# A change to a kernel

A Trainium2 kernel in raw Bass. Each change is traced through the code before it is run; then its result is given, and at the end why.

## The inputs

From the reference program:

~~~python
D_MODEL = 1024
BATCH = 1
SEQ = 512
DEPTH = 1
DEC_BATCH = 8
DEC_SEQ = 8
PAST_LEN = 4096
PAGE_SIZE = 128
CONV_WIDTH = 3
CONV_DIM = D_MODEL
GLA_HEADS = 4
GLA_DK = D_MODEL // 2 // GLA_HEADS
GLA_DV = D_MODEL // GLA_HEADS
GLA_RANK = 16
GLA_TAU = 16.0
GLA_CHUNK = 16
D_FF = 2816
EPS = 1e-6
IN_SIZES = (CONV_DIM, CONV_DIM, CONV_DIM,
            GLA_HEADS * GLA_DK, GLA_HEADS * GLA_DK, GLA_HEADS * GLA_DV, GLA_HEADS * GLA_DV, GLA_RANK,
            D_MODEL, D_MODEL)
IN_COLS = sum(IN_SIZES)
kernel_name = "hybrid_conv_gla_convffn_step"
_drawn_inputs = setup_inputs
def setup_inputs(seed: int = 0) -> dict:
    key = jax.random.key(seed)
    ks = jax.random.split(key, 32)
    nrm = jax.random.normal
    f32 = jnp.float32
    d = D_MODEL
    hk = GLA_HEADS * GLA_DK
    return {
        "x_prompt": nrm(ks[0], (BATCH, SEQ, d), f32),
        "x_sample": nrm(ks[1], (DEC_BATCH, DEC_SEQ, d), f32),
        "c_prompt": nrm(ks[2], (BATCH, d), f32),
        "c_sample": nrm(ks[3], (DEC_BATCH, d), f32),
        "state_conv_mix": nrm(ks[4], (DEPTH, DEC_BATCH, CONV_WIDTH - 1, CONV_DIM), f32),
        "state_gla": 0.3 * nrm(ks[5], (DEPTH, DEC_BATCH, GLA_HEADS, GLA_DK, GLA_DV), f32),
        "state_conv_ffn": nrm(ks[6], (DEPTH, DEC_BATCH, CONV_WIDTH - 1, D_FF), f32),
        "w_ada": 0.5 * d ** -0.5 * nrm(ks[7], (DEPTH, d, 6 * d), f32),
        "b_ada": 0.01 * nrm(ks[8], (DEPTH, 6 * d), f32),
        "norm_pre1": 1.0 + 0.1 * nrm(ks[9], (DEPTH, d), f32),
        "norm_post1": 1.0 + 0.1 * nrm(ks[10], (DEPTH, d), f32),
        "norm_pre2": 1.0 + 0.1 * nrm(ks[11], (DEPTH, d), f32),
        "norm_post2": 1.0 + 0.1 * nrm(ks[12], (DEPTH, d), f32),
        "w_in": d ** -0.5 * nrm(ks[13], (DEPTH, d, IN_COLS), f32),
        "conv_w": CONV_WIDTH ** -0.5 * nrm(ks[14], (DEPTH, CONV_WIDTH, CONV_DIM), f32),
        "conv_b": 0.01 * nrm(ks[15], (DEPTH, CONV_DIM), f32),
        "w_a2": GLA_RANK ** -0.5 * nrm(ks[16], (DEPTH, GLA_RANK, hk), f32),
        "b_a": 0.1 * nrm(ks[17], (DEPTH, hk), f32),
        "gla_norm": 1.0 + 0.1 * nrm(ks[18], (DEPTH, GLA_HEADS, GLA_DV), f32),
        "w_out": d ** -0.5 * nrm(ks[19], (DEPTH, d, d), f32),
        "w_up": d ** -0.5 * nrm(ks[20], (DEPTH, d, 2 * D_FF), f32),
        "ffn_conv_w": CONV_WIDTH ** -0.5 * nrm(ks[21], (DEPTH, CONV_WIDTH, D_FF), f32),
        "ffn_conv_b": 0.01 * nrm(ks[22], (DEPTH, D_FF), f32),
        "w_down": D_FF ** -0.5 * nrm(ks[23], (DEPTH, D_FF, d), f32),
    }
def setup_inputs(seed=0):
    import zlib
    import numpy as np
    out = dict(_drawn_inputs(seed))
    spreads = {}
    factors = {'conv_b': 45.381, 'gla_norm': 3.847, 'ffn_conv_b': 22.245}
    for name, (base, spread) in spreads.items():
        noise = np.random.default_rng([zlib.crc32(name.encode()), seed]).standard_normal(out[name].shape)
        drawn = base * np.exp(spread * noise) if base else spread * noise
        out[name] = __import__('jax').numpy.asarray(drawn.astype(out[name].dtype))
    for name, factor in factors.items():
        out[name] = (out[name] * factor).astype(out[name].dtype)
    return out
~~~

## The kernel

This version passes the check below. Parts that the changes do not touch are left out, as marked.

~~~python
import numpy as np
import concourse.bass as bass
from concourse import mybir
F32 = mybir.dt.float32
F32R = mybir.dt.float32r
I32 = mybir.dt.int32
ALU = mybir.AluOpType
ACT = mybir.ActivationFunctionType
P = 128
D = 1024
KT = D // P
SEQ = 512
NS, TS = 8, 8
T = SEQ + NS * TS
HALF = T // 2
TT = 5
ROWS = [P, P, P, P, NS * TS]
HEADS, DK, DV = 4, 128, 256
RANK = 16
FF = 2816
FT = FF // P
# ... lines 22 to 24 left out
EXT = 2 + SEQ + NS * (2 + TS)
# ... lines 26 to 28 left out
IN_Q, IN_K, IN_V = 3 * D, 3 * D + HEADS * DK, 3 * D + 2 * HEADS * DK
# ... lines 30 to 33 left out
TILE_K, TILE_Q, TILE_V = 0, HEADS, 2 * HEADS
TILE_C1 = TILE_V + 8
TILE_C2 = TILE_C1 + 4 * KT
TILE_WO = TILE_C2 + 2 * KT
# ... lines 38 to 42 left out
MIXED = (0, 1, 2, 4, 3)
# ... lines 44 to 50 left out
def layer_program(nc, a):
    base = 1152
    at = base
    def place(name, shape, dtype=F32, offset=None):
# ... lines 55 to 59 left out
        return nc.alloc_sbuf_tensor_at(name, shape, dtype, offset=offset)
    raw = [place(f"raw{i}", [P, 1024]) for i in range(2)]
    w_hi = [place(f"w_hi{i}", [P, 1024], F32R) for i in range(4)]
    w_lo = [place(f"w_lo{i}", [P, 1024], F32R) for i in range(4)]
    x_at = at
    x_tok = place("x_tok", [P, TT, D])
    v_tok = place("v_tok", [P, TT, D], offset=x_at)
    h_at = at
    h_hi = place("h_hi", [P, KT, T], F32R)
    h_lo = place("h_lo", [P, KT, T], F32R)
    g_at = at
    at += 106496
    ada_first = place("ada_first", [P, KT, 2 * D], offset=g_at)
# ... lines 73 to 75 left out
    suf = place("suf", [P, HEADS, T], offset=g_at + 27648)
# ... lines 77 to 81 left out
    h32 = place("h32", [P, KT, T], offset=g_at + 69632)
# ... lines 83 to 90 left out
    rows_ada0 = place("rows_ada0", [P, 512], offset=g_at + 96256)
# ... lines 92 to 121 left out
    rows_mix = place("rows_mix", [P, P], offset=t_at + 1536)
    rows_ff0 = place("rows_ff0", [P, 3, P], offset=t_at + 2048)
    w_lr = place("w_lr", [P, KT, 32], offset=t_at + 3584)
    w_a2 = place("w_a2", [P, HEADS * DK], offset=t_at + 4608)
    lr = place("lr", [P, HALF], offset=t_at + 6656)
# ... lines 127 to 130 left out
    prm = place("prm", [P, 124])
# ... lines 132 to 134 left out
    c_wide = place("c_wide", [P, KT, 32])
    fold_sum = place("fold_sum", [P, 64], offset=g_at + 66560)
    fold_all = place("fold_all", [P, 9])
    mix0 = place("mix0", [P, 16, KT])
    ff0 = place("ff0", [P, 16, FT])
    mod = place("mod", [P, 48, 9])
    ident = place("ident", [P, P])
    mask = place("mask", [P, 7, 64])
    own = place("own", [P, 7, 2])
    mul1 = place("mul1", [P, KT, 9])
# ... lines 145 to 158 left out
    bank = [nc.alloc_psum_tensor(f"pair{i}", [P, 2, 512], F32) for i in range(4)]
    def one_bank(b):
        return bank[b // 2][:, b % 2, :]
    B_ADA, PRE1, POST1, PRE2, POST2, CW, CB, B_A, GN = 0, 48, 56, 64, 72, 80, 104, 112, 116
    FW, FB = 0, 66
    sems = {}
    def S(name):
        if name not in sems:
            sems[name] = nc.alloc_semaphore(name)
        return sems[name]
    w_in, w_up, w_down, w_out, w_ada = (a[n][0] for n in ("w_in", "w_up", "w_down", "w_out", "w_ada"))
    def in_cols(c0):
        return w_in[:, c0:c0 + P].rearrange("(k p) c -> p k c", p=P)
    def spread(v, n):
        if len(v.shape) == 2:
            return v.rearrange("p (m o) -> p m o", o=1).to_broadcast([v.shape[0], v.shape[1], n])
        return v.rearrange("p k (m o) -> p k m o", o=1).to_broadcast([v.shape[0], v.shape[1], v.shape[2], n])
# ... lines 176 to 183 left out
    gated = [cv[:, 0:T], ext[:, 0:T]]
    def halves(buf):
        return buf.rearrange("p (a t) -> p a t", a=2)
    def out2(pair):
        return bank[pair][:, :, 0:HALF]
    def conv_pieces(pair, buf, first, s_step, s_skip):
        s_at = first + SEQ
        smp = buf[:, s_at:s_at + NS * s_step].rearrange("p (s w) -> p s w", w=s_step)[:, :, s_skip:s_skip + TS]
        return [
            (bank[pair][:, 0, 0:HALF], buf[:, first:first + HALF], 0, HALF),
            (bank[pair][:, 1, 0:SEQ - HALF], buf[:, first + HALF:first + SEQ], HALF, SEQ),
            (bank[pair][:, 1, SEQ - HALF:HALF].rearrange("p (s w) -> p s w", w=TS), smp, SEQ, T),
        ]
    def piece(buf, lo, hi):
        v = buf[:, lo:hi]
        return v.rearrange("p (s w) -> p s w", w=TS) if lo == SEQ else v
    def c1_pair(j, i):
# ... lines 201 to 213 stand in the diff
        landed_at.append((raw_name(n), so_far[raw_name(n)]))
# ... lines 215 to 222 stand in the diff
    def wo_pair(t):
        return (2 * t + 2) % 3
    def w_pair(n):
        slot = n % 4
        if TILE_WO <= n < TILE_UP:
            slot = WO_SLOT[n - TILE_WO]
            if slot is None:
                return wo_own[n - TILE_WO]
        return w_hi[slot], w_lo[slot]
# ... lines 232 to 235 left out
    def flat(pair):
        return bank[pair][:, :, :].rearrange("p a c -> p (a c)")
    items = []
    for lv, B in enumerate(LEVELS):
# ... lines 240 to 246 left out
        return sum(1 for it in items if it[0] <= lv)
# ... lines 248 to 255 left out
    def qd_exp(act, lv):
        B = LEVELS[lv]
# ... lines 258 to 266 left out
        act.activation(dst, src, ACT.Exp, scale=TAU_INV).then_inc(S("qd_exp"), 1)
# ... lines 268 to 322 left out
    def tails(dve, dst, name):
        dve.tensor_copy(dst[:, 0:2], ext[:, SEQ:SEQ + 2]).then_inc(S(name), 1)
        last = ext[:, S0E:EXT].rearrange("p (s w) -> p s w", w=TS + 2)[:, :, TS:TS + 2]
        dve.tensor_copy(dst[:, 2:18].rearrange("p (s w) -> p s w", w=2), last).then_inc(S(name), 1)
    def dve_level(dve, lv):
        B = LEVELS[lv]
        if B:
# ... lines 330 to 343 left out
            def side(buf, s, last=False):
# ... lines 345 to 354 left out
    def take_item(dve, i):
        lv, chunks = items[i]
        B = LEVELS[lv]
        src = one_bank(7)
# ... lines 359 to 403 left out
    def h2_views(t):
        m = ROWS[t]
        src = bank[3][:, :, :].rearrange("p a (k t) -> p (a k) t", t=P)[:, :, 0:m]
        dst = h2_32[:, :, 0:m]
        if t // 4 == 0:
            mul, add = (v.to_broadcast([P, KT, P]) for v in (mul2[:, :, 0:1], mod[:, 24:32, 0:1]))
        else:
            src = src.rearrange("p k (s t) -> p k s t", t=TS)
            dst = dst.rearrange("p k (s t) -> p k s t", t=TS)
            mul, add = (spread(v, TS) for v in (mul2[:, :, 1:9], mod[:, 24:32, 1:9]))
        return src, dst, mul, add
    def h2_scale(dve, x):
        src, dst, mul, _ = h2_views(MIXED[x])
# ... lines 417 to 421 left out
    def h2_shift(dve, x):
        _, dst, _, add = h2_views(MIXED[x])
        dve.wait_ge(S("h2_mul"), x + 1)
        dve.tensor_tensor(dst, dst, add, ALU.add).then_inc(S("h2_done"), 1)
    def h2_low(dve, x):
# ... lines 427 to 429 left out
        dve.tensor_tensor(h_lo[:, :, P * t:P * t + m], h2_32[:, :, 0:m], h_hi[:, :, P * t:P * t + m].bitcast(F32),
                          ALU.subtract).then_inc(S("h2_lo_done"), 1)
    with nc.Block() as block:
        @block.sync
        def _(sp):
            def load_raw(n, src):
                if raw_free(n) > 0:
                    sp.wait_ge(S("w_lo_done"), raw_free(n))
                dst = raw_tile(n)[:, :]
                if len(src.shape) == 3:
                    dst = dst.rearrange("p (k c) -> p k c", k=src.shape[1])
                if in_blocks(n) == 1:
                    sp.dma_start(dst, src).then_inc(S(raw_name(n)), 16)
                else:
                    for i in range(KT):
                        sp.dma_start(dst[:, i, :], src[:, i, :]).then_inc(S(raw_name(n)), 16)
# ... lines 446 to 449 left out
            def load_ada(x):
                if x >= 4:
                    sp.wait_ge(S("ada_mm"), (x - 4) // 2 + 1)
                c0 = 2 * D + 512 * (x // 4)
                sp.dma_start(k2(ada_raw[x % 4]), ada_v[x % 4, :, :, c0:c0 + 512]).then_inc(S(f"ada_raw_in{x % 4}"), 16)
            for t in (0, 1, NCH, 3, 2):
                src = a["x_sample"].rearrange("b t d -> (b t) d") if t == NCH else a["x_prompt"][0, P * t:P * t + P, :]
                sp.dma_start(x_tok[0:ROWS[t], t, :], src).then_inc(S(f"x_in{t}"), 16)
            small = []
            r = 0
            for name in ("b_ada", "norm_pre1", "norm_post1", "norm_pre2", "norm_post2"):
                n = a[name].shape[1] // P
                small.append((rows[r:r + n, :], a[name].rearrange("o (j p) -> (o j) p", p=P)))
                r += n
            small.append((rows[r:r + 24, :], a["conv_w"][0].rearrange("w (j p) -> (w j) p", p=P)))
            small.append((rows[r + 24:r + 32, :], a["conv_b"].rearrange("o (j p) -> (o j) p", p=P)))
            small.append((rows[r + 32:r + 36, :], a["b_a"].rearrange("o (j p) -> (o j) p", p=P)))
            small.append((rows[r + 36:r + 44, :], a["gla_norm"][0].rearrange("h (j p) -> (h j) p", p=P)))
            small.append((rows_ffn[0:66, :], a["ffn_conv_w"][0].rearrange("w (j p) -> (w j) p", p=P)))
            small.append((rows_ffn[66:88, :], a["ffn_conv_b"].rearrange("o (j p) -> (o j) p", p=P)))
            small.append((rows_mix[:, :], a["state_conv_mix"][0].rearrange("s w (j p) -> (s w j) p", p=P)))
            ffr = a["state_conv_ffn"][0].rearrange("s w (j p) -> (s w j) p", p=P)
# ... lines 472 to 493 stand in the diff
                load_raw(TILE_V + n, v_w[n % 4, :, :, 512 * (n // 4):512 * (n // 4) + 512])
                if n < 2:
                    load_c1(TILE_C1 + 2 + n)
                elif n < 6:
                    load_ada(n - 2)
            def load_c2(n):
                load_raw(TILE_C2 + n, in_cols((IN_R, IN_GB)[n % 2] + P * (n // 2)))
            for n in (TILE_C1, TILE_C1 + 1):
                load_c1(n)
            for i in range(4, 4 * KT):
                load_c1(TILE_C1 + i)
# ... lines 505 to 561 left out
            for x, t in enumerate(LAST):
                dst = a["y_prompt"][0, P * t:P * t + P, :] if t < NCH else a["y_sample"].rearrange("b t d -> (b t) d")
                for half in range(2):
                    cols = slice(512 * half, 512 * half + 512)
                    sp.wait_ge(S("y_out"), 2 * x + half + 1)
                    sp.dma_start(dst[:, cols], x_tok[0:ROWS[t], t, cols]).then_inc(S("out_stored"), 16)
# ... lines 568 to 572 left out
        def _(pool):
            pool.memset(ident[:, :], 0.0).then_inc(S("p_set"), 1)
# ... lines 575 to 589 left out
            pool.affine_select(out=sides, in_=sides, compare_op=ALU.is_ge, fill=0.0, base=0,
                               pattern=[[-72, 2], [-32, 2], [-2 * TS, 2]], channel_multiplier=1).then_inc(S("p_sel"), 1)
            pool.wait_ge(S("p_sel"), 8)
            pool.affine_select(out=sides, in_=sides, compare_op=ALU.is_ge, fill=0.0, base=TS - 1,
                               pattern=[[72, 2], [32, 2], [2 * TS, 2]], channel_multiplier=-1).then_inc(S("p_sel"), 1)
            pool.wait_ge(S("p_sel"), 9)
            pool.tensor_tensor(own[:, 4:6, :], own[:, 0:2, :], own[:, 2:4, :], ALU.add).then_inc(S("p_sel"), 1)
            pool.wait_ge(S("p_sel"), 10)
            pool.tensor_tensor(own[:, 6, :], own[:, 4, :], own[:, 5, :], ALU.add).then_inc(S("consts"), 1)
            def low(n, hi, lo, done):
                pool.wait_ge(S("w_hi_done"), done)
# ... lines 601 to 608 stand in the diff
                    low(r, w_hi[r][:, :], w_lo[r][:, :], g * 4 + (r + 1))
            with pool.Fori(TILE_C1 // 4, TILE_C2 // 4) as g:
                for r in range(4):
                    low(TILE_C1 + r, w_hi[r][:, :], w_lo[r][:, :], g * 4 + (r + 1))
            for r in range(4):
                low(TILE_C2 + r, w_hi[r][:, :], w_lo[r][:, :], TILE_C2 + r + 1)
            pool.wait_ge(S("decayed"), 2)
            pool.memset(q_own[:, :], 0.0).then_inc(S("p_set"), 1)
            pool.wait_ge(S("p_set"), 6)
            pool.wait_ge(S("back"), KT)
            for h in range(HEADS):
                if h == 0:
# ... lines 621 to 625 left out
                pool.tensor_tensor(k_own[:, :, :], k_tok[:, NCH, :].rearrange("p (o d) -> p o d", o=1)
                                   .to_broadcast([P, 2, DK]), spread(own[:, 6, :], DK), ALU.mult).then_inc(S("k_own"), 1)
                pool.tensor_copy(q_own[:, :].rearrange("p (s w) -> p s w", w=32 + TS)[:, :, 0:TS],
                                 q[:, h, SEQ:T].rearrange("p (s w) -> p s w", w=TS)).then_inc(S("q_own"), 1)
                for r in range(4 if h < HEADS - 1 else KT):
                    n = TILE_C2 + 4 * h + 4 + r
                    hi, lo = w_pair(n)
                    if n == TILE_WO + 1:
                        pool.wait_ge(S("w_lo_done"), TILE_WO)
# ... lines 635 to 641 left out
        def _(act):
            def high(n, turn=0):
                if isinstance(turn, int):
                    n, turn = n + 4 * turn, 0
                if n >= TILES:
                    return
                name, count = raw_landed(n)
                act.wait_ge(S(name), turn * 32 + count)
                dst = w_pair(n)[0][:, :]
                if not TILE_WO <= n < TILE_UP:
                    if n >= 4:
                        act.wait_ge(S("ring_free"), turn * 4 + (freed(n) - 4))
                elif WO_SLOT[n - TILE_WO] is not None:
                    act.wait_ge(S("ring_free"), TILE_C2 + 4 * (HEADS - 1) + WO_SLOT[n - TILE_WO] + 1)
                elif n == TILE_WO + 1:
                    act.wait_ge(S("w_lo_done"), TILE_WO - 1)
                elif n == TILE_WO + 5:
                    act.wait_ge(S("os_mm"), HEADS)
                    act.wait_ge(S("state_stored"), 16 * HEADS)
                    act.wait_ge(S("s_stored2"), 64)
                act.activation(dst, raw_tile(n)[:, :], ACT.Copy).then_inc(S("w_hi_done"), 1)
# ... lines 663 to 667 left out
            for x, t in enumerate((0, NCH, 2)):
                n = ROWS[t]
                act.wait_ge(S(f"x_in{t}"), 16)
                if x > 0:
                    act.wait_ge(S("x_sq"), x)
                act.activation(sq0[0:n, :], x_tok[0:n, t, :], ACT.Square, accum_out=st_x[0:n, 0, t:t + 1]) \
                   .then_inc(S("x_sq"), 1)
            act.wait_ge(S("x_sq"), 3)
            act.wait_ge(S("x_sq_odd"), 2)
            for n, t, w in ((P, 0, NCH), (NS * TS, NCH, 1)):
                act.activation(st_x[0:n, 1, t:t + w], st_x[0:n, 0, t:t + w], ACT.Sqrt, bias=eps[0:n, :],
                               scale=1.0 / D).then_inc(S("x_root"), 1)
# ... lines 680 to 702 stand in the diff
                high(n + 3)
                dst = (k if n < 4 else q)[:, n % 4, :]
# ... lines 705 to 713 stand in the diff
                    act.wait_ge(S("h_lo_done"), KT)
                    act.activation(h_smp_hl[:, :, 0:64], h_hi[:, :, SEQ:T].bitcast(F32), ACT.Copy).then_inc(S("stacked"), 1)
                    act.activation(h_smp_hl[:, :, 64:P], h_lo[:, :, SEQ:T].bitcast(F32), ACT.Copy).then_inc(S("stacked"), 1)
            act.wait_ge(S("z_abs"), 4)
            act.activation(suf[:, :, :], suf[:, :, :], ACT.Exp, scale=-1.0).then_inc(S("z_abs"), 1)
            act.wait_ge(S("z_abs"), 5)
            act.activation(suf[:, :, :], suf[:, :, :], ACT.Ln, bias=one[:, :]).then_inc(S("z_abs"), 1)
            for n in range(TILE_V, TILE_C1):
                high(n + 3)
                if n % 4 == 3:
                    for t in range(TT):
                        m, c = ROWS[t], (n - TILE_V) // 4
                        if t < TT - 1:
                            act.wait_ge(S("v_mm"), (TT - 1) * c + t + 1)
                        else:
                            act.wait_ge(S("ring_free"), n + 1)
                        src, cols = one_bank(V_BANK[c][t]), slice(512 * c, 512 * c + 512)
                        if t == NCH:
                            act.activation(v_tok[0:m, t, cols], src[64:P, :], ACT.Copy).then_inc(S("v_done"), 1)
                            act.activation(v_tok[64:P, t, cols], src[0:m, :], ACT.Copy).then_inc(S("v_done"), 1)
                        else:
                            act.activation(v_tok[:, t, cols], src[:, :], ACT.Copy).then_inc(S("v_done"), 1)
            for j in range(KT):
                n = TILE_C1 + 4 * j
                high(n + 3)
                act.wait_ge(S("ring_free"), n + 1)
                if j > 0:
                    act.wait_ge(S("u_done"), 3 * j)
                act.activation(halves(buf_a[:, :]), out2(c1_pair(j, 0)), ACT.Copy).then_inc(S("cg_done"), 1)
# ... lines 743 to 746 left out
                else:
                    act.wait_ge(S("level_set"), KT)
                    act.activation(suf[:, :, :], suf[:, :, :], ACT.Exp, scale=TAU_INV).then_inc(S("exps"), 1)
                if j == KT - 1:
                    act.activation(pre[:, :, :], pre[:, :, :], ACT.Exp, scale=TAU_INV).then_inc(S("exps"), 1)
# ... lines 752 to 755 left out
                act.wait_ge(S("ring_free"), n + 4)
                if j > 0:
                    act.wait_ge(S("ya_done"), j)
                act.activation(halves(buf_b[:, :]), out2(c1_pair(j, 3)), ACT.Sigmoid).then_inc(S("sga_done"), 1)
# ... lines 760 to 764 left out
            for h in range(HEADS):
                n = TILE_C2 + 4 * h
                last = h == HEADS - 1
# ... lines 768 to 860 left out
            for n in range(TILE_DN, TILES):
# ... lines 862 to 868 left out
                if n == TILE_DN + 10:
                    for t in range(TT):
# ... lines 871 to 885 left out
                        act.activation(y_half[0:m, t, :], one_bank(t)[0:m, :], ACT.Copy).then_inc(S("yh_done"), 1)
            for x, t in enumerate(LAST):
# ... lines 888 to 890 left out
                if t == NCH:
                    act.activation(smp_low[:, 1, :], one_bank((TT + t) % 8)[64:P, :], ACT.Copy).then_inc(S("smp_low"), 1)
# ... lines 893 to 902 left out
        def _(dve):
            dve.wait_ge(S("c_sig"), 1)
            dve.tensor_tensor(c_t[:, :].rearrange("p (j s) -> p s j", j=KT),
                              one_bank(2)[:, 0:72].rearrange("p (s j) -> p s j", j=KT),
                              c_sig[:, :].rearrange("p (s j) -> p s j", j=KT), ALU.mult).then_inc(S("c_split"), 1)
            c_view = c_t[:, :].rearrange("p (j s) -> p j s", j=KT)
            dve.wait_ge(S("c_split"), 1)
            dve.tensor_copy(c_wide[:, :, 0:9], c_view).then_inc(S("c_split"), 1)
            dve.memset(c_wide[:, :, 9:32], 0.0).then_inc(S("c_split"), 1)
            dve.wait_ge(S("consts"), 1)
            dve.tensor_tensor(fold_sum[:, :], ident[:, 0:64], ident[:, 64:P], ALU.add).then_inc(S("c_split"), 1)
            dve.wait_ge(S("c_split"), 4)
            dve.tensor_tensor(fold_all[:, :], fold_sum[:, 0:9], fold_sum[:, 32:41], ALU.add).then_inc(S("c_split"), 1)
            for t in range(1, TT, 2):
# ... lines 917 to 919 left out
                dve.scalar_tensor_tensor(sq1[:, :], x_tok[:, t, :], 1.0, x_tok[:, t, :], ALU.mult, ALU.mult,
                                         accum_out=st_x[:, 0, t:t + 1]).then_inc(S("x_sq_odd"), 1)
            for n, t, w in ((P, 0, NCH), (NS * TS, NCH, 1)):
                dve.wait_ge(S("x_root"), t // NCH + 1)
                dve.reciprocal(st_x[0:n, 2, t:t + w], st_x[0:n, 1, t:t + w]).then_inc(S("rstd"), 1)
            dve.wait_ge(S("rstd"), 2)
            for t in range(TT):
                n = ROWS[t]
                dve.tensor_scalar(x_tok[0:n, t, :], x_tok[0:n, t, :], st_x[0:n, 2, t:t + 1], None, ALU.mult) \
                   .then_inc(S("xn_done"), 1)
# ... lines 930 to 972 stand in the diff
                dve.tensor_scalar(halves(pre[:, h, :]), out2(3), prm[:, B_A + h:B_A + h + 1], 0.0, ALU.add, ALU.min) \
                   .then_inc(S("z_min"), 1)
            dve.memset(score[:, :, :], 0.0).then_inc(S("zeroed"), 1)
            dve.wait_ge(S("z_abs"), 6)
            dve.wait_ge(S("z_min"), 4)
            dve.tensor_tensor(pre[:, :, :], pre[:, :, :], suf[:, :, :], ALU.subtract).then_inc(S("z_min"), 1)
            dve.wait_ge(S("z_min"), 5)
            dve.memset(suf[:, :, :], 0.0).then_inc(S("level_set"), 1)
            dve.memset(ext[:, 0:2], 0.0).then_inc(S("zeroed"), 1)
            for c in range(2):
                dve.wait_ge(S("v_done"), 6 * (c + 1))
                v_smp = v_tok[:, NCH, 512 * c:512 * c + 512]
                dve.tensor_tensor(v_smp, v_smp, one_bank(V_BANK[c][NCH])[:, :], ALU.add).then_inc(S("v_summed"), 1)
# ... lines 986 to 988 left out
            for j in range(KT):
# ... lines 990 to 996 left out
                dve.tensor_copy(hist, mix0[:, :, j].rearrange("p (s w) -> p s w", w=2)).then_inc(S("hist"), 1)
                dve.wait_ge(S("cg_done"), j + 1)
                dve.wait_ge(S("ring_free"), n + 2)
                for src, dst, lo, hi in conv_pieces(c1_pair(j, 1), ext, 2, TS + 2, 2):
                    dve.tensor_tensor(dst, src, piece(buf_a, lo, hi), ALU.mult).then_inc(S("u_done"), 1)
# ... lines 1002 to 1013 left out
                dve.wait_ge(S("ring_free"), n + 3)
                for src, cvp, lo, hi in conv_pieces(c1_pair(j, 2), cv, 0, TS + 2, 2):
                    dve.tensor_tensor(piece(y_a[:, j, :], lo, hi), src, cvp, ALU.mult).then_inc(S("t_done"), 1)
# ... lines 1017 to 1146 left out
            def ffn_mid(i):
                for e in range(2):
# ... lines 1149 to 1176 left out
                    dve.tensor_tensor(row(f_smp, j)[:, 64:P], buf_b[:, SEQ:T], row(f_smp, j)[:, 0:64].bitcast(F32),
                                      ALU.subtract).then_inc(S("f_lo_done"), 1)
# ... lines 1179 to 1191 left out
            dve.tensor_tensor(y_half[0:64, NCH, :], one_bank(NCH)[0:64, :], smp_low[:, 0, :], ALU.add).then_inc(S("yh_done"), 1)
            dve.wait_ge(S("f_sq"), TT)
            dve.wait_ge(S("gate_done"), 4)
            for t in range(TT):
# ... lines 1196 to 1199 left out
                dve.tensor_tensor(y_half[0:m, t, :], y_half[0:m, t, :], gate2[0:m, g, 0:512], ALU.mult).then_inc(S("fin_a"), 1)
            for x, t in enumerate(LAST):
                m, g = ROWS[t], t // 4
                y_last = one_bank((TT + t) % 8)[0:m, :]
                last = buf_fin[0:m, x % 2, :]
                if t == NCH:
                    dve.wait_ge(S("smp_low"), 2)
                    dve.tensor_tensor(smp_low[:, 1, :], y_last, smp_low[:, 1, :], ALU.add).then_inc(S("smp_low"), 1)
# ... lines 1208 to 1212 left out
                dve.tensor_tensor(last, y_last, gate2[0:m, g, 512:1024], ALU.mult).then_inc(S("fin_a"), 1)
# ... lines 1214 to 1216 left out
                dve.wait_ge(S("fin_a"), TT + x + 1)
                for half, scaled in enumerate((y_half[0:m, t, :], last)):
                    y = x_tok[0:m, t, 512 * half:512 * half + 512]
                    dve.scalar_tensor_tensor(y, scaled, st_f[0:m, 0, t:t + 1], y, ALU.mult, ALU.add).then_inc(S("y_out"), 1)
        @block.tensor
        def _(pe):
            pe.wait_ge(S("consts"), 1)
            pe.wait_ge(S("c_in"), 32)
# ... lines 1225 to 1278 stand in the diff
                        ins = pe.matmul(one_bank(6)[rows, 0:HALF], w_lr[:, x, :], h32[:, x, HALF * half:HALF * half + HALF],
# ... lines 1280 to 1300 stand in the diff
                    for w, x, p in ((hi, x_hi, 0), (hi, x_lo, 1), (lo, x_hi, 2)):
                        for half in token_halves:
                            ins = pe.matmul(bank[pair][:, half, 0:HALF], w[:, i, :],
                                            x[:, i, HALF * half:HALF * half + HALF],
# ... lines 1305 to 1334 stand in the diff
                wh, wl = k2(w_hi[n % 4]), k2(w_lo[n % 4])
                for t in tiles:
                    m = ROWS[t]
                    if smp is not None and t == NCH:
                        dst = one_bank(banks[t])
                        first_i, last_i = smp[:, 2 * g, :], smp[:, 2 * g + 1, :]
                        pe.matmul(dst, first_i, wh[:, 0, :], start=first, stop=False)
                        pe.matmul(dst[0:64, :], first_i[:, 0:64], wl[:, 0, :], start=False, stop=False)
                        pe.matmul(dst[0:64, :], last_i[:, 0:64], wl[:, 1, :], start=False, stop=False)
                        ins = pe.matmul(dst, last_i, wh[:, 1, :], start=False, stop=last)
                        continue
                    for i in range(2):
                        xh = x_hi[:, 2 * g + i, P * t:P * t + m]
                        xl = x_lo[:, 2 * g + i, P * t:P * t + m]
                        for p, (x, w) in enumerate(((xh, wh), (xh, wl), (xl, wh))):
# ... lines 1350 to 1354 left out
            for n in range(8):
                c = n // 4
                pe.wait_ge(S("w_lo_done"), TILE_V + n + 1)
                if n == 0:
                    pe.wait_ge(S("kq_done"), 7)
                    pe.wait_ge(S("z_min"), 4)
                if n == 4:
                    pe.wait_ge(S("kq_done"), 8)
# ... lines 1363 to 1368 left out
                ins.then_inc(S("ring_free"), 1)
            def score_item(i):
                lv, chunks = items[i]
                B = LEVELS[lv]
# ... lines 1373 to 1383 left out
                for c in chunks:
                    w = ROWS[c]
                    for h in range(HEADS):
                        wide = max(B, 16) if B else 32
                        for g in range(w // 32):
# ... lines 1389 to 1391 left out
                            else:
# ... lines 1393 to 1395 left out
                                first = (h * T + P * c) // 2 if B < 8 else (h * SEQ + P * c) // 2
# ... lines 1397 to 1496 left out
            def sample_deltas(h):
# ... lines 1498 to 1500 left out
                for u in range(2):
                    for s in range(4):
                        side = slice(64 * (s % 2) + 32 * (s // 2), 64 * (s % 2) + 32 * (s // 2) + 32)
# ... lines 1504 to 1626 left out
            def ftails_to_rows():
                pe.wait_ge(S("ftail_done"), 2 * FT)
                for i in range(4):
                    lo, m = ((P * i, (P, P, 96)[i]) if i < 3 else (0, 44))
# ... lines 1631 to 1680 left out
    for name, shape in _OUTS:
# ... lines 1682 to 1685 left out
~~~

## The check

Each version is built for the chip and then run in the instruction-level simulator with its race detector on. The run must end, and the outputs must be finite and agree with the reference within bounds. A version can fail by a data race, a semaphore race, a deadlock, NaN or inf, wrong values, a read of memory that it has not written, or a refusal by the build. The simulator fills memory that was never written with NaN and refuses most reads of bytes that still belong to an earlier tile.

## Change 1, to the kernel above

~~~diff
--- before.py
+++ after.py
@@ -201,13 +201,13 @@
         return (4 * j + i) % 3
     ada_raw = [raw_c[i] for i in (0, 1, 4, 5)]
     def raw_tile(n):
-        if TILE_C1 <= n < TILE_WO and n % 4 > 1:
+        if n == 2 or TILE_C1 <= n < TILE_WO and n % 4 > 1:
             return raw_c[n % 4]
         return raw[n % 2]
     def in_blocks(n):
-        return KT if n < TILE_V or TILE_C1 <= n < TILE_WO else 1
+        return KT if 3 <= n < TILE_V or TILE_C1 <= n < TILE_WO else 1
     def raw_name(n):
-        return f"raw_c_in{n % 4}" if TILE_C1 <= n < TILE_WO and n % 4 > 1 else f"raw_in{n % 2}"
+        return f"raw_c_in{n % 4}" if n == 2 or TILE_C1 <= n < TILE_WO and n % 4 > 1 else f"raw_in{n % 2}"
     landed_at, so_far = [], {}
     for n in range(TILES):
         so_far[raw_name(n)] = so_far.setdefault(raw_name(n), 0) + 16 * in_blocks(n)
@@ -215,8 +215,8 @@
     def raw_landed(n):
         return landed_at[n]
     def raw_free(n):
-        if n < 2 or TILE_C1 + 2 <= n < TILE_C1 + 4:
-            return 0
+        if n < 3 or TILE_C1 + 2 <= n < TILE_C1 + 4:
+            return 0 if n < 3 else 3
         return n - 3 if TILE_C1 + 4 <= n < TILE_WO + 2 else n - 1
     def m_row(j):
         return j % 2 * HEADS + j // 2
@@ -472,22 +472,31 @@
             for i in range(3):
                 n = min(P, 352 - P * i)
                 small.append((rows_ff0[0:n, i, :], ffr[P * i:P * i + n, :]))
+            def load_ada_first(i, half):
+                src = w_ada[P * i:P * i + P, 0:2 * D].rearrange("p (s h c) -> p s h c", s=2, h=2)
+                dst = ada_first[:, i, :].rearrange("p (s h c) -> p s h c", s=2, h=2)
+                sp.dma_start(dst[:, :, half, :], src[:, :, half, :]).then_inc(S(f"ada_in{i}"), 16)
             for i in range(KT):
-                sp.dma_start(ada_first[:, i, :], w_ada[P * i:P * i + P, 0:2 * D]).then_inc(S(f"ada_in{i}"), 16)
+                load_ada_first(i, 0)
                 for dst, src in small[3 * i:3 * i + 3]:
                     sp.dma_start(dst, src).then_inc(S("rows_in"), 16)
             load_raw(TILE_K, in_cols(IN_K))
             sp.dma_start(w_lr[:, :, 0:RANK], w_in[:, IN_LR:IN_LR + RANK].rearrange("(k p) c -> p k c", p=P)) \
               .then_inc(S("lr_in"), 16)
+            load_ada_first(0, 1)
             load_raw(TILE_K + 1, in_cols(IN_K + DK))
+            for i in (1, 2):
+                load_ada_first(i, 1)
+            load_raw(TILE_K + 2, in_cols(IN_K + 2 * DK))
+            for i in range(3, KT):
+                load_ada_first(i, 1)
             sp.wait_ge(S("lr_zero"), 2)
             for g in range(4):
                 sp.dma_start(w_a2[32 * g:32 * g + RANK, :], a["w_a2"][0]).then_inc(S("a2_in"), 16)
-            for h in range(2, HEADS):
-                load_raw(TILE_K + h, in_cols(IN_K + h * DK))
+            load_raw(TILE_K + 3, in_cols(IN_K + 3 * DK))
             for h in range(HEADS):
                 load_raw(TILE_Q + h, in_cols(IN_Q + h * DK))
-            sp.wait_ge(S("back0"), 1)
+            sp.wait_ge(S("back0"), 2)
             sp.wait_ge(S("x_sq"), 3)
             v_w = w_in[:, IN_V:IN_V + D].rearrange("(g k p) c -> g p k c", p=P, k=2)
             for n in range(8):
@@ -601,8 +610,7 @@
                 pool.tensor_tensor(lo, raw_tile(n)[:, :], hi.bitcast(F32), ALU.subtract).then_inc(S("w_lo_done"), 1)
             pool.memset(w_lr[:, :, RANK:32], 0.0).then_inc(S("lr_zero"), 1)
             pool.memset(w_a2[:, :], 0.0).then_inc(S("lr_zero"), 1)
-            pool.wait_ge(S("w_lo_done"), 2)
-            for n in (2, 3):
+            for n in range(4):
                 low(n, w_hi[n][:, :], w_lo[n][:, :], n + 1)
             with pool.Fori(1, TILE_C1 // 4) as g:
                 for r in range(4):
@@ -680,23 +688,30 @@
             for t in range(TT):
                 n = ROWS[t]
                 act.wait_ge(S("x_tr"), t + 1)
-                src = bank[2 + t % 2][:, :, :].rearrange("p a (k t) -> p (a k) t", t=P)[:, :, 0:n]
+                src = bank[1 + t % 2][:, :, :].rearrange("p a (k t) -> p (a k) t", t=P)[:, :, 0:n]
                 act.activation(h32[:, :, P * t:P * t + n], src, ACT.Copy).then_inc(S("x_ch"), 1)
-            act.wait_ge(S("ada0_mm"), 1)
-            act.activation(rows_ada0[:, :], one_bank(0)[:, :], ACT.Copy).then_inc(S("rows0_done"), 1)
-            high(0)
-            act.wait_ge(S("h_smp"), 2)
-            for i in range(KT):
-                if i < 4:
-                    act.wait_ge(S("h32_done"), i + 1)
+            def h_high(i):
+                if i % 4 == 0:
+                    act.wait_ge(S("h32_act"), i // 4 + 1)
+                    act.wait_ge(S("h_smp"), i // 2 + 2)
                 else:
-                    act.activation(h32[:, i, 0:SEQ], h32[:, i, 0:SEQ], ACT.Identity, bias=mod[:, i, 0:1],
-                                   scale=mul1[:, i, 0:1]).then_inc(S("h32_act"), 1)
-                    act.wait_ge(S("h32_act"), i - 3)
+                    act.wait_ge(S("h32_done"), 3 * (i // 4) + i % 4)
                 act.activation(h_hi[:, i, :], h32[:, i, :], ACT.Copy).then_inc(S("h_hi_done"), 1)
-                if i == 3:
+            for half in range(2):
+                act.wait_ge(S("ada0_mm"), half + 1)
+                act.activation(rows_ada0[:, 0:256], one_bank(7)[:, 0:256], ACT.Copy).then_inc(S("rows0_done"), 1)
+                i = 4 * half
+                act.wait_ge(S("mul1_done"), 3 * (half + 1))
+                act.activation(h32[:, i, 0:SEQ], h32[:, i, 0:SEQ], ACT.Identity, bias=mod[:, i, 0:1],
+                               scale=mul1[:, i, 0:1]).then_inc(S("h32_act"), 1)
+                h_high(i)
+                if half == 0:
+                    high(0)
+                for x in range(1, 4):
+                    h_high(i + x)
+                if half == 0:
                     high(1)
-            high(2)
+                    high(2)
             act.wait_ge(S("lr_mm"), 1)
             act.activation(lr[:, :], one_bank(6)[:, 0:HALF], ACT.Copy).then_inc(S("lr_done"), 1)
             for n in range(8):
@@ -705,9 +720,10 @@
                 act.wait_ge(S("ring_free"), n + 1)
                 act.activation(halves(dst), out2(n % 3), ACT.Copy, scale=1.0 if n < 4 else DK ** -0.5) \
                    .then_inc(S("kq_done"), 1)
-                if n < 4:
-                    act.wait_ge(S("z_mm"), n + 1)
-                    act.activation(halves(suf[:, n, :]), out2(3), ACT.Abs, bias=prm[:, B_A + n:B_A + n + 1]) \
+                if 2 <= n < 6:
+                    z = n - 2
+                    act.wait_ge(S("z_mm"), z + 1)
+                    act.activation(halves(suf[:, z, :]), out2(3), ACT.Abs, bias=prm[:, B_A + z:B_A + z + 1]) \
                        .then_inc(S("z_abs"), 1)
                 if n == 4:
                     act.wait_ge(S("h_hi_done"), KT)
@@ -930,43 +946,42 @@
             dve.wait_ge(S("rows_tr"), 1)
             dve.tensor_copy(prm[:, :], one_bank(6)[:, 0:124]).then_inc(S("prm_done"), 1)
             dve.tensor_copy(ffp[:, :], one_bank(6)[:, P:P + 88]).then_inc(S("prm_done"), 1)
-            dve.tensor_copy(mix0[:, :, :].rearrange("p a j -> p (a j)"), one_bank(7)[:, 0:P]).then_inc(S("prm_done"), 1)
-            dve.tensor_copy(ff0[:, :, :].rearrange("p a j -> p (a j)"), one_bank(7)[:, P:P + 352]) \
+            dve.tensor_copy(mix0[:, :, :].rearrange("p a j -> p (a j)"), one_bank(0)[:, 0:P]).then_inc(S("prm_done"), 1)
+            dve.tensor_copy(ff0[:, :, :].rearrange("p a j -> p (a j)"), one_bank(0)[:, P:P + 352]) \
                .then_inc(S("prm_done"), 1)
-            def first_low(n):
-                dve.wait_ge(S("w_hi_done"), n + 1)
-                dve.tensor_tensor(w_lo[n][:, :], raw[n][:, :], w_hi[n][:, :].bitcast(F32), ALU.subtract).then_inc(S("w_lo_done"), 1)
-            dve.wait_ge(S("back0"), 1)
+            def quarter(v, half, b):
+                if len(v.shape) == 2:
+                    return v.rearrange("p (s h g b) -> p s h g b", s=2, h=2, g=2)[:, :, half, :, b]
+                return v.rearrange("p (s h g b) n -> p s h g b n", s=2, h=2, g=2)[:, :, half, :, b, :]
             dve.wait_ge(S("prm_done"), 4)
-            dve.tensor_tensor(mod[:, 0:16, :].rearrange("p (g b) s -> p g b s", g=4),
-                              one_bank(4).rearrange("p (b g s) -> p g b s", b=4, g=4)[:, :, :, 0:9],
-                              spread(prm[:, 0:16].rearrange("p (g b) -> p g b", g=4), 9), ALU.add).then_inc(S("mod_done"), 1)
-            dve.wait_ge(S("mod_done"), 1)
-            dve.scalar_tensor_tensor(mul1[:, :, :], mod[:, 8:16, :], 1.0, spread(prm[:, PRE1:PRE1 + 8], 9),
-                                     ALU.add, ALU.mult).then_inc(S("mul1_done"), 1)
-            dve.wait_ge(S("mul1_done"), 1)
-            def h_low(i):
-                if i >= 4:
-                    dve.wait_ge(S("h32_act"), i - 3)
-                dve.wait_ge(S("h_hi_done"), i + 1)
-                dve.tensor_tensor(h_lo[:, i, :], h32[:, i, :], h_hi[:, i, :].bitcast(F32), ALU.subtract) \
-                   .then_inc(S("h_lo_done"), 1)
-            def h_prompt(i):
-                dve.tensor_scalar(h32[:, i, 0:SEQ], h32[:, i, 0:SEQ], mul1[:, i, 0:1], mod[:, i, 0:1], ALU.mult, ALU.add) \
-                   .then_inc(S("h32_done"), 1)
-            dve.wait_ge(S("x_ch"), TT)
-            h_smp = h32[:, :, SEQ:T].rearrange("p k (s t) -> p k s t", t=TS)
-            dve.tensor_tensor(h_smp, h_smp, spread(mul1[:, :, 1:9], TS), ALU.mult).then_inc(S("h_smp"), 1)
-            h_prompt(0)
-            dve.wait_ge(S("h_smp"), 1)
-            dve.tensor_tensor(h_smp, h_smp, spread(mod[:, 0:8, 1:9], TS), ALU.add).then_inc(S("h_smp"), 1)
-            for i in range(1, 4):
-                h_prompt(i)
-            dve.wait_ge(S("h_smp"), 2)
-            for i in range(KT):
-                h_low(i)
-                if i in (1, 3):
-                    first_low(i // 2)
+            for half in range(2):
+                blocks = slice(4 * half, 4 * half + 4)
+                dve.wait_ge(S("back0"), half + 1)
+                for b in range(2):
+                    back = one_bank(7)[:, 256 + P * b:256 + P * b + P].rearrange("p (s g n) -> p s g n", s=2, g=2)[:, :, :, 0:9]
+                    dve.tensor_tensor(quarter(mod[:, 0:16, :], half, b), back, spread(quarter(prm[:, 0:16], half, b), 9),
+                                      ALU.add).then_inc(S("mul1_done"), 1)
+                dve.wait_ge(S("mul1_done"), 3 * half + 2)
+                dve.scalar_tensor_tensor(mul1[:, blocks, :], mod[:, 8 + 4 * half:12 + 4 * half, :], 1.0,
+                                         spread(prm[:, PRE1 + 4 * half:PRE1 + 4 * half + 4], 9), ALU.add, ALU.mult) \
+                   .then_inc(S("mul1_done"), 1)
+                dve.wait_ge(S("mul1_done"), 3 * half + 3)
+                if half == 0:
+                    dve.wait_ge(S("x_ch"), TT)
+                h_smp = h32[:, blocks, SEQ:T].rearrange("p k (s t) -> p k s t", t=TS)
+                dve.tensor_tensor(h_smp, h_smp, spread(mul1[:, blocks, 1:9], TS), ALU.mult).then_inc(S("h_smp"), 1)
+                dve.wait_ge(S("h_smp"), 2 * half + 1)
+                dve.tensor_tensor(h_smp, h_smp, spread(mod[:, blocks, 1:9], TS), ALU.add).then_inc(S("h_smp"), 1)
+                for i in range(4 * half + 1, 4 * half + 4):
+                    dve.tensor_scalar(h32[:, i, 0:SEQ], h32[:, i, 0:SEQ], mul1[:, i, 0:1], mod[:, i, 0:1], ALU.mult, ALU.add) \
+                       .then_inc(S("h32_done"), 1)
+                dve.wait_ge(S("h_smp"), 2 * half + 2)
+                for i in range(4 * half, 4 * half + 4):
+                    dve.wait_ge(S("h_hi_done"), i + 1)
+                    dve.wait_ge(S("h32_done"), 3 * (i // 4) + i % 4)
+                    dve.tensor_tensor(h_lo[:, i, :], h32[:, i, :], h_hi[:, i, :].bitcast(F32), ALU.subtract) \
+                       .then_inc(S("h_lo_done"), 1)
+            dve.memset(fold_sum[:, 0:1], 0.0).then_inc(S("mod_done"), 1)
             for h in range(HEADS):
                 dve.wait_ge(S("z_mm"), h + 1)
                 dve.wait_ge(S("z_abs"), h + 1)
@@ -1225,54 +1240,53 @@
             pe.transpose(one_bank(2)[:, 0:72], rows_c[0:72, :], ident[0:72, 0:72]).then_inc(S("c_tr"), 1)
             def parameters():
                 pe.wait_ge(S("rows_in"), 16 * 15)
-                pe.wait_ge(S("x_ch"), 4)
                 pe.transpose(one_bank(6)[:, 0:124], rows[0:124, :], ident[0:124, 0:124])
                 pe.transpose(one_bank(6)[:, P:P + 88], rows_ffn[0:88, :], ident[0:88, 0:88])
-                pe.transpose(one_bank(7)[:, 0:P], rows_mix[:, :], ident[:, :])
+                pe.transpose(one_bank(0)[:, 0:P], rows_mix[:, :], ident[:, :])
                 for i in range(3):
                     n = min(P, 352 - P * i)
-                    ins = pe.transpose(one_bank(7)[:, P + P * i:P + P * i + n], rows_ff0[0:n, i, :], ident[0:n, 0:n])
+                    ins = pe.transpose(one_bank(0)[:, P + P * i:P + P * i + n], rows_ff0[0:n, i, :], ident[0:n, 0:n])
                 ins.then_inc(S("rows_tr"), 1)
-            def ada(dst, i, hi, lo, first, last):
-                for p, w in enumerate((hi, lo)):
-                    ins = pe.matmul(dst, c_hl[:, i, :], w, start=first and p == 0, stop=last and p == 1)
-                return ins
             spare = one_bank(1)
             def keep_warm(n):
                 for _ in range(n):
                     pe.transpose(spare[:, 0:P], ident[:, :], ident[:, :])
-            def ada_first_rows(i):
-                pe.wait_ge(S(f"ada_in{i}"), 16)
+            def ada_first_rows(i, half):
+                pe.wait_ge(S(f"ada_in{i}"), 16 * (half + 1))
                 for g in range(4):
-                    ins = pe.matmul(one_bank(0)[32 * g:32 * g + 32, :], c_wide[:, i, :], ada_first[:, i, 512 * g:512 * g + 512],
+                    c0 = D * (g // 2) + 512 * half + 256 * (g % 2)
+                    ins = pe.matmul(one_bank(7)[32 * g:32 * g + 32, 0:256], c_wide[:, i, :], ada_first[:, i, c0:c0 + 256],
                                     start=i == 0, stop=i == KT - 1)
                 if i == KT - 1:
                     ins.then_inc(S("ada0_mm"), 1)
+            def ada_first_back(half):
+                pe.wait_ge(S("rows0_done"), half + 1)
+                for b in range(2):
+                    ins = pe.transpose(one_bank(7)[:, 256 + P * b:256 + P * b + P], rows_ada0[:, P * b:P * b + P], ident[:, :])
+                ins.then_inc(S("back0"), 1)
             keep_warm(36)
             pe.wait_ge(S("c_split"), 3)
-            for i in range(KT):
-                if i < TT:
-                    n = ROWS[i]
-                    pe.wait_ge(S("xn_done"), i + 1)
-                    if i >= 2:
-                        pe.wait_ge(S("x_ch"), i - 1)
-                    for m in range(KT):
-                        dst = bank[2 + i % 2][:, m // 4, P * (m % 4):P * (m % 4) + n]
-                        ins = pe.transpose(dst, x_tok[0:n, i, P * m:P * m + P], ident[0:n, 0:n])
-                    ins.then_inc(S("x_tr"), 1)
-                ada_first_rows(i)
-                if i == TT:
-                    parameters()
-                if i < KT - 1:
-                    keep_warm(6)
-            pe.wait_ge(S("rows0_done"), 1)
-            for b in range(4):
-                ins = pe.transpose(one_bank(4)[:, P * b:P * b + P], rows_ada0[:, P * b:P * b + P], ident[:, :])
-            ins.then_inc(S("back0"), 1)
+            for i in range(2):
+                ada_first_rows(i, 0)
+            for t in range(TT):
+                n = ROWS[t]
+                pe.wait_ge(S("xn_done"), t + 1)
+                if t == 0:
+                    pe.wait_ge(S("c_split"), 1)
+                if t >= 2:
+                    pe.wait_ge(S("x_ch"), t - 1)
+                for m in range(KT):
+                    dst = bank[1 + t % 2][:, m // 4, P * (m % 4):P * (m % 4) + n]
+                    ins = pe.transpose(dst, x_tok[0:n, t, P * m:P * m + P], ident[0:n, 0:n])
+                ins.then_inc(S("x_tr"), 1)
+                ada_first_rows(t + 2, 0)
+            parameters()
+            ada_first_rows(KT - 1, 0)
+            keep_warm(6)
+            ada_first_back(0)
             keep_warm(12)
             def lr_rows(i):
-                if i < 4:
-                    pe.wait_ge(S("h32_done"), i + 2)
+                pe.wait_ge(S("h_hi_done"), i + 2)
                 for half in range(2):
                     for x in (i, i + 1):
                         rows = slice(64 * half + 32 * (x % 2), 64 * half + 32 * (x % 2) + 32)
@@ -1280,21 +1294,19 @@
                                         start=i == 0, stop=i == KT - 2)
                 if i == KT - 2:
                     ins.then_inc(S("lr_mm"), 1)
-            def first_pass(n, p):
+            def key_block(n, p, i):
                 hi, lo = kc(w_hi[n]), kc(w_lo[n])
                 w, x = ((hi, h_hi), (lo, h_hi), (hi, h_lo))[p]
-                for i in range(KT):
-                    if n == 0 and p == 0:
-                        pe.wait_ge(S("h_hi_done"), i + 1)
-                    elif n == 0 and p == 2:
-                        pe.wait_ge(S("h_lo_done"), i + 1)
-                    for half in range(2):
-                        ins = pe.matmul(bank[n][:, half, 0:HALF], w[:, i, :], x[:, i, HALF * half:HALF * half + HALF],
-                                        start=i == 0 and p == 0, stop=i == KT - 1 and p == 2)
-                    if n == 0 and p == 0 and i % 2:
-                        lr_rows(i - 1)
-                if p == 2:
-                    ins.then_inc(S("ring_free"), 1)
+                for token_half in range(2):
+                    ins = pe.matmul(bank[n][:, token_half, 0:HALF], w[:, i, :], x[:, i, HALF * token_half:HALF * token_half + HALF],
+                                    start=i == 0 and p == 0, stop=i == KT - 1 and p == 2)
+                return ins
+            def key_pass(n, p):
+                pe.wait_ge(S("w_lo_done" if p == 1 else "w_hi_done"), n + 1)
+                for i in range(4):
+                    if n == 0 and p != 1:
+                        pe.wait_ge(S("h_lo_done" if p == 2 else "h_hi_done"), i + 1)
+                    key_block(n, p, i)
             def channel_tile(hi, lo, pair, xs, part=None, token_halves=(0, 1)):
                 x_hi, x_lo = xs
                 for i in range(KT) if part is None else range(4 * part, 4 * part + 4):
@@ -1305,30 +1317,61 @@
                                             start=i == 0 and p == 0, stop=i == KT - 1 and p == 2)
                 if part != 0 and token_halves[-1] == 1:
                     ins.then_inc(S("ring_free"), 1)
+            pe.wait_ge(S("prm_done"), 4)
+            pe.wait_ge(S("x_ch"), TT)
+            key_pass(0, 0)
+            pe.wait_ge(S("mul1_done"), 2)
+            ada_first_rows(0, 1)
+            ada_first_rows(1, 1)
             pe.wait_ge(S("lr_in"), 16)
             pe.wait_ge(S("lr_zero"), 2)
-            pe.wait_ge(S("prm_done"), 4)
-            pe.wait_ge(S("mod_done"), 1)
-            for p in range(2):
-                for n in range(2):
-                    pe.wait_ge(S("w_lo_done" if p else "w_hi_done"), n + 1)
-                    first_pass(n, p)
-            for n in range(8):
-                if n < 2:
-                    first_pass(n, 2)
-                else:
+            lr_rows(0)
+            lr_rows(2)
+            key_pass(0, 2)
+            ada_first_rows(2, 1)
+            key_pass(1, 0)
+            ada_first_rows(3, 1)
+            key_pass(0, 1)
+            ada_first_rows(4, 1)
+            key_pass(1, 2)
+            key_pass(2, 0)
+            ada_first_rows(5, 1)
+            ada_first_rows(6, 1)
+            ada_first_rows(7, 1)
+            key_pass(2, 2)
+            ada_first_back(1)
+            key_pass(1, 1)
+            key_pass(2, 1)
+            for i in range(4, KT):
+                pe.wait_ge(S("h_hi_done"), i + 1)
+                for p in range(2):
+                    for n in range(3):
+                        key_block(n, p, i)
+                if i % 2:
+                    lr_rows(i - 1)
+            for n in range(3):
+                for i in range(4, KT):
+                    if n == 0:
+                        pe.wait_ge(S("h_lo_done"), i + 1)
+                    ins = key_block(n, 2, i)
+                ins.then_inc(S("ring_free"), 1)
+            for n in range(2, 8):
+                if n >= 3:
                     pe.wait_ge(S("w_lo_done"), n + 1)
-                    if n >= 3:
-                        pe.wait_ge(S("kq_done"), n - 2)
+                    pe.wait_ge(S("kq_done"), n - 2)
                     channel_tile(kc(w_hi[n % 4]), kc(w_lo[n % 4]), n % 3, (h_hi, h_lo))
+                if n < 6:
+                    z = n - 2
+                    pe.wait_ge(S("mod_done"), 1)
+                    pe.wait_ge(S("lr_done"), 1)
                 if n < 4:
                     pe.wait_ge(S("lr_done"), 1)
                     pe.wait_ge(S("a2_in"), 64)
-                    if n > 0:
-                        pe.wait_ge(S("z_min"), n)
+                    if z > 0:
+                        pe.wait_ge(S("z_min"), z)
                     for half in range(2):
                         side = slice(64 * half, 64 * half + 64)
-                        ins = pe.matmul(bank[3][:, half, 0:HALF], w_a2[side, DK * n:DK * n + DK], lr[side, :],
+                        ins = pe.matmul(bank[3][:, half, 0:HALF], w_a2[side, DK * z:DK * z + DK], lr[side, :],
                                         start=True, stop=True)
                     ins.then_inc(S("z_mm"), 1)
             def token_tiles(n, g, banks, x_hi, x_lo, first, last, done, tiles=range(TT), smp=None):
~~~

### Trace

1. The diff, hunk by hunk.
 - `raw_tile`, `in_blocks`, `raw_name`: tile 2 moves to `raw_c[2]` with semaphore `raw_c_in2`. Tiles 0 to 2 load as one DMA each.
 - `raw_free`: 0 for n < 3, and 3 for TILE_C1+2 and +3.
 - SP: `ada_first` arrives in two halves on `ada_in{i}`, the key tiles are interleaved with them, and `back0` is awaited at 2.
 - Pool: `low` now covers tiles 0 to 3.
 - ACT: `x_tr` sources become pairs 1 and 2. The ada rows go through bank 7 in halves, `h_high` is new, and the Abs step moves to 2 <= n < 6 with z = n - 2.
 - DVE: mix0/ff0 are read from bank 0; mod, mul1, h32 and h_lo are made in halves; a one-column memset increments `mod_done`.
 - PE: `ada_first_rows(i, half)`, `ada_first_back`, `key_block` and `key_pass` are new, and the main key/query loop is `range(2, 8)` with rewritten gate products.

2. Raw slots. Is a raw slot reused too early? Tile 3 uses raw[1] and waits `w_lo_done` >= 2, so tile 1 has been consumed. Tile 4 waits for 3 and needs only tile 0 done. TILE_C1+2 waits for 3, which covers tile 2 in `raw_c[2]`. The counts come from `so_far`: `raw_in0` is 16 after tile 0 and 144 after tile 4; `raw_c_in2` is 16 after tile 2. These agree with the DMAs issued. The address of `raw_c[2]` is in left-out lines, so its overlap cannot be decided.

3. `ada_in{i}`. Half 0 and half 1 each add 16, and SP issues half 1 with no wait on the half-0 consumer. PE waits `16 * (half + 1)`. Can the wait for 16 be met by increments of both DMAs? The Trainium skill's DMA page says that two DMAs in flight on one semaphore can fill each other's count, and that completion is not FIFO per issuing engine. Nothing printed separates the pair. This is a possible semaphore fault, dependent on overlap: `load_ada_first(0, 1)` comes after seven other first halves, the small loads, tile 0 and `w_lr`. It stays open as a risk.

4. PSUM at the front.
 - Bank 7 columns 0:256 take half 0. ACT copies them after `ada0_mm` >= 1, and PE transposes into columns 256:512 only after `rows0_done` >= 1. Half 1 starts after `mul1_done` >= 2, which follows both DVE reads of the back columns.
 - Bank 0 parameters are read before `prm_done` 4, and `key_pass(0, 0)` waits for that.
 - Banks 2 to 5 are freed by `pe.wait_ge(S("x_ch"), TT)`, and the c product in bank 2 by `c_split` >= 1 at t = 0.
 - `start=i == 0` for half 1 clears bits of bank 7, but the back columns hold only transposes, which do not accumulate. No conflict results.

5. The h chain. For half 0, DVE brings `mul1_done` to 3, `h_smp` to 2 and `h32_done` to 3. ACT waits `mul1_done` >= 3, makes `h32_act` 1, then `h_high(0)` waits for 1 and 2. Blocks 1 to 3 wait `h32_done` 1, 2, 3. For half 1, `h_high(4)` waits `h32_act` 2 and `h_smp` 4, and blocks 5 to 7 wait 4, 5, 6. DVE supplies 6, 4 and 6 in total. `h_lo_done` reaches 8. Every target can be reached.

6. PE before the loop. `key_pass(0, 0)` needs `w_hi_done` 1 and `h_hi_done` 4, which ACT gives with `high(0)` and blocks 0 to 3. `key_pass(1, 0)` and `key_pass(2, 0)` need 2 and 3, from `high(1)` and `high(2)`, issued before ACT waits for the second `ada0_mm`. Pool supplies `w_lo_done` 1 to 3. `lr_rows` runs at 0, 2, 4, 6, and the last one increments `lr_mm`. Three `ring_free` increments follow, so this stretch completes.

7. The gate products. PE code in the loop:
 `if n < 6:` sets `z = n - 2` and waits `mod_done` and `lr_done`. Then a separate `if n < 4:` holds the `w_a2` matmuls and `ins.then_inc(S("z_mm"), 1)`.
 - n = 2: z = 0, product made, `z_mm` = 1.
 - n = 3: waits `kq_done` >= 1, runs its tile, z = 1, waits `z_min` >= 1, product made, `z_mm` = 2.
 - n = 4: waits `kq_done` >= 2, runs its tile, z = 2. `n < 4` is false, so no product and no increment.
 - n = 5: z = 3, again none. n = 6, 7: none.
 Since the loop starts at 2, `z_mm` gets exactly two increments in the printed code.

8. Who waits for more? ACT, for 2 <= n < 6, waits `z_mm` >= z + 1, that is 1, 2, 3, 4 at n = 2, 3, 4, 5. DVE, `for h in range(HEADS)`, waits `z_mm` >= h + 1, up to 4. Both need four. Could a left-out line increment `z_mm`? Every printed reader of it pairs with this loop, and the old code made the four there with n = 0 to 3; the hunk shows the whole loop without an omission.

9. Following it to the stop. ACT at n = 4 issues `high(7)`, adds `kq_done` 5, then waits `z_mm` >= 3. DVE finishes h = 0 and 1 and waits `z_mm` >= 3 at h = 2. PE can run tile 7, because `kq_done` >= 5 and `w_lo_done` >= 8 are met. It then enters the value loop and waits `w_lo_done` >= TILE_V + 1 = 9. That needs `high(8)`, which ACT issues only at n = 5. Pool waits for the same `w_hi_done` 9. PE, ACT, DVE and Pool all stand still, and no engine still moving can raise `z_mm`.

10. Remaining places. The `fold_sum` memset follows the last read of `fold_sum` on DVE, and DVE's waits between the two on its own later work, such as `mul1_done` >= 3, order it. It also carries `mod_done` after both halves' reads of bank 7, so PE's pair-3 write for z = 0 is ordered. SP's `back0` >= 2 is met by the second `ada_first_back`.

11. Weighing. The missing third and fourth gate products stop the kernel on every schedule. The shared `ada_in{i}` count is met earlier in time but depends on whether the detector counts two DMAs of one queue as unordered. The certain fault ranks first: the forecast is a run that never ends, with ACT and DVE waiting for `z_mm` 3.

Verdict before the run: it deadlocks (chance of passing: 2 in 100).

### Result

The version failed with a semaphore race.

~~~text
SemaphoreRace: SP (I-193) increments semaphore 105:ada_in0 from 16 to 32 and is not ordered after PE (I-3164)'s wait for it >= 16, which can be met by SP (I-168) (incremented it to 16) and also by this update: on hardware the wait may pass after either.
~~~

## Trying a fix

Step 3 found it: SP I-168 and I-193 are both halves' loads on `ada_in0`; I-3164 is PE's half-0 wait. The wait cures it without a new semaphore. Also mended: steps 7 to 9's missing products and Pool's loop calling `raw_tile(2)` for `raw[0]`; ACT also gets a wait for `x_ch` >= TT.

~~~diff
--- before.py
+++ after.py
@@ -476,4 +476,6 @@
                 src = w_ada[P * i:P * i + P, 0:2 * D].rearrange("p (s h c) -> p s h c", s=2, h=2)
                 dst = ada_first[:, i, :].rearrange("p (s h c) -> p s h c", s=2, h=2)
+                if half == 1:
+                    sp.wait_ge(S(f"ada_in{i}"), 16)
                 sp.dma_start(dst[:, :, half, :], src[:, :, half, :]).then_inc(S(f"ada_in{i}"), 16)
             for i in range(KT):
@@ -615,5 +617,5 @@
             with pool.Fori(1, TILE_C1 // 4) as g:
                 for r in range(4):
-                    low(r, w_hi[r][:, :], w_lo[r][:, :], g * 4 + (r + 1))
+                    low(4 + r, w_hi[r][:, :], w_lo[r][:, :], g * 4 + (r + 1))
             with pool.Fori(TILE_C1 // 4, TILE_C2 // 4) as g:
                 for r in range(4):
@@ -702,4 +704,5 @@
                 act.activation(rows_ada0[:, 0:256], one_bank(7)[:, 0:256], ACT.Copy).then_inc(S("rows0_done"), 1)
                 i = 4 * half
+                act.wait_ge(S("x_ch"), TT)
                 act.wait_ge(S("mul1_done"), 3 * (half + 1))
                 act.activation(h32[:, i, 0:SEQ], h32[:, i, 0:SEQ], ACT.Identity, bias=mod[:, i, 0:1],
@@ -1365,6 +1368,4 @@
                     pe.wait_ge(S("mod_done"), 1)
                     pe.wait_ge(S("lr_done"), 1)
-                if n < 4:
-                    pe.wait_ge(S("lr_done"), 1)
                     pe.wait_ge(S("a2_in"), 64)
                     if z > 0:
~~~

SP's wait puts each second increment after the sixteen that PE's first wait counts, and rests only on SP's own earlier load. Four `z_mm` increments now match ACT and DVE; Pool's loop reads `raw[0]` for tiles 6, 10 and 14; ACT sees its `x_ch` copies complete. No semaphore or space is added. What remains is the left-out address of `raw_c[2]` and of the other overlays, which may hide a data race. Chance of passing: 77 in 100.

The patched version passed the check.

The run confirms that the patched version meets the check; it was not run on a chip. The new SP wait cures the race rather than quieting it. It gives up overlap: a row block's second half, and every SP load behind it, is held until that block's first half has landed. Neither the `z_mm`, the `low(4 + r, ...)` nor the `x_ch` hunk was tested alone, so the run does not show that each was needed.

## Why change 1 failed

The rule behind the message: an uncounted increment that could meet the wait in place of a counted one must be ordered after the wait or after the increments that it counts. Before the change, each `ada_in{i}` had one DMA. On a chip the race can do harm: the Trainium skill's DMA page says that a DMA's 16 comes from engines finishing independently, so a second-half increment could replace a missing first-half one, and PE would read part of `ada_first` early.

The trace in hindsight. Step 3 found the pair but called it "a possible semaphore fault, dependent on overlap", and left it "open as a risk". Step 11 then ranked it below the hang, although it said that the race is met earlier. The assumption left unchecked was that the DMAs must really overlap in the run. What matters is whether the second increment is ordered after the wait or after the increments that it counts, and step 3 had already established that nothing printed separates the pair.

The hang of steps 7 to 9 stands on the printed lines, though no run showed it. The patched version does not have it, since the products there sit under `if n < 6:`.

Step 2 followed raw slots only on the loading side. No step checked which raw buffer Pool's `low(r, w_hi[r][:, :], ...)` inside `pool.Fori(1, TILE_C1 // 4)` reads. With `raw_tile(2)` now `raw_c[2]`, tiles 6, 10 and 14 would take their low parts from the wrong buffer (not run). Earlier the parity `raw[n % 2]` protected it. The patched version uses `low(4 + r, ...)`.

Step 5 checked that the counts can be reached, not what they order. At half 0 ACT's Identity on `h32` rests on `mul1_done` >= 3, which DVE reaches before its own wait for `x_ch` >= TT. The largest `x_ch` wait printed ahead of it is PE's for 3, but ACT's last two copies into `h32` are covered all the same: they come before its `rows_ada0` copy, whose `rows0_done` PE awaits before `back0`, which DVE awaits before it raises `mul1_done`. The patched version waits for `x_ch` >= TT there.

To carry over. When one DMA is split in two on the same semaphore and the consumer waits for the first part's count, look for a line that orders the second increment after that wait or after the first part's increments; without one it is a semaphore race whatever the distance between them, and it can be reported before a later certain hang. When one index of a buffer-choosing function is special-cased, recheck every loop that passes that index as a stand-in for later ones.
